# A change to a kernel

A Trainium2 kernel in Tile for eight cores. Each change is traced through the code before it is run; then its result is given, and at the end why.

## The inputs

From the reference program:

~~~python
D_MODEL = 1024
BATCH = 1
SEQ = 1024
DEPTH = 1
HEAD_DIM = 64
ATTN_HEADS = 8
ATTN_KV_HEADS = 2
ATTN_GROUP = ATTN_HEADS // ATTN_KV_HEADS
WINDOW = 128
ATTN_WIDTH = ATTN_HEADS * HEAD_DIM
ATTN_KV_WIDTH = ATTN_KV_HEADS * HEAD_DIM
RET_HEADS = 4
RET_HEAD_DIM = 128
RET_WIDTH = RET_HEADS * RET_HEAD_DIM
RET_CHUNK = 128
PEER_HEADS = 8
PEER_N_KEYS = 128
PEER_N_EXPERTS = PEER_N_KEYS * PEER_N_KEYS
PEER_QUERY_DIM = 256
PEER_HALF_DIM = PEER_QUERY_DIM // 2
PEER_TOPK = 16
PEER_BLOCK = 128
DEEPNORM_ALPHA = (2 * DEPTH) ** 0.25
DEEPNORM_BETA = (8 * DEPTH) ** -0.25
LN_EPS = 1e-5
GN_EPS = 1e-5
IN_SPLITS = (ATTN_WIDTH, ATTN_KV_WIDTH, ATTN_KV_WIDTH, RET_WIDTH, RET_WIDTH, RET_WIDTH, RET_WIDTH, D_MODEL, D_MODEL)
IN_WIDTH = sum(IN_SPLITS)
V_COLUMN_GROUPS = (2, 5)
kernel_name = "hybrid_swa_retention_peer_deepnorm"
_drawn_inputs = setup_float32
def setup_float32(seed: int = 0) -> dict:
    key = jax.random.key(0)
    ks = jax.random.split(key, 16)
    f32 = jnp.float32
    def normal(k, shape, scale):
        return jax.random.normal(k, shape, f32) * scale
    col_scale = np.concatenate([np.full((w,), DEEPNORM_BETA if i in V_COLUMN_GROUPS else 1.0, np.float32)
                                for i, w in enumerate(IN_SPLITS)])
    return {
        "x": normal(ks[0], (BATCH, SEQ, D_MODEL), 1.0),
        "w_in": normal(ks[1], (DEPTH, D_MODEL, IN_WIDTH), D_MODEL ** -0.5) * jnp.asarray(col_scale),
        "attn_sinks": normal(ks[2], (DEPTH, ATTN_HEADS), 0.5),
        "ret_gn_gain": 1.0 + normal(ks[3], (DEPTH, RET_WIDTH), 0.02),
        "w_attn_branch": normal(ks[4], (DEPTH, ATTN_WIDTH, D_MODEL), DEEPNORM_BETA * ATTN_WIDTH ** -0.5),
        "w_ret_branch": normal(ks[5], (DEPTH, RET_WIDTH, D_MODEL), DEEPNORM_BETA * RET_WIDTH ** -0.5),
        "w_out": normal(ks[6], (DEPTH, D_MODEL, D_MODEL), DEEPNORM_BETA * D_MODEL ** -0.5),
        "ln_mix_gain": 1.0 + normal(ks[7], (DEPTH, D_MODEL), 0.02),
        "ln_mix_bias": normal(ks[8], (DEPTH, D_MODEL), 0.02),
        "w_peer_query": normal(ks[9], (DEPTH, D_MODEL, PEER_HEADS * PEER_QUERY_DIM), D_MODEL ** -0.5),
        "peer_sub_keys": normal(ks[10], (DEPTH, 2, PEER_N_KEYS, PEER_HALF_DIM), PEER_HALF_DIM ** -0.5),
        "peer_down": normal(ks[11], (DEPTH, PEER_N_EXPERTS, D_MODEL), D_MODEL ** -0.5),
        "peer_up": normal(ks[12], (DEPTH, PEER_N_EXPERTS, D_MODEL), DEEPNORM_BETA),
        "ln_ffn_gain": 1.0 + normal(ks[13], (DEPTH, D_MODEL), 0.02),
        "ln_ffn_bias": normal(ks[14], (DEPTH, D_MODEL), 0.02),
    }
def setup_float32(seed=0):
    import zlib
    import numpy as np
    out = dict(_drawn_inputs(seed))
    spreads = {}
    factors = {'attn_sinks': 4.683, 'ret_gn_gain': 5.16, 'ln_ffn_gain': 2.741, 'ln_ffn_bias': 2.873}
    for name, (base, spread) in spreads.items():
        noise = np.random.default_rng([zlib.crc32(name.encode()), seed]).standard_normal(out[name].shape)
        drawn = base * np.exp(spread * noise) if base else spread * noise
        out[name] = __import__('jax').numpy.asarray(drawn.astype(out[name].dtype))
    for name, factor in factors.items():
        out[name] = (out[name] * factor).astype(out[name].dtype)
    return out
def setup_inputs():
    return {k: jnp.asarray(v).astype(jnp.bfloat16) for k, v in setup_float32(0).items()}
~~~

## The kernel

This version passes the check below.

~~~python
import contextlib
import ml_dtypes
import numpy as np
import concourse.bass as bass
import concourse.tile as tile
from concourse import mybir
AF = mybir.ActivationFunctionType
ALU = mybir.AluOpType
AX = mybir.AxisListType
BF = mybir.dt.bfloat16
FH = mybir.dt.float16
F32 = mybir.dt.float32
U32 = mybir.dt.uint32
GRP = [list(range(8))]
ALPHA = 2.0 ** 0.25
EPS = 1e-5
def input_shard_spec():
    return {}
def _tables():
    h = np.arange(4, dtype=np.float64)
    lg = np.log1p(-(2.0 ** (-5.0 - h)))
    pos = np.arange(128, dtype=np.float64)
    diff = pos[None, :] - pos[:, None]
    dec = np.where(diff >= 0, np.exp(np.maximum(diff, 0)[None] * lg[:, None, None]), 0.0)
    decT = dec.transpose(1, 0, 2)
    kd = np.exp((127.0 - pos)[:, None] * lg[None, :])
    kd = np.repeat(kd[:, :, None], 128, axis=2)
    qd = np.exp((pos + 1.0)[None, :] * lg[:, None])
    qd = np.broadcast_to(qd[None], (128, 4, 128))
    tab = np.stack([decT, kd, qd], axis=1).astype(np.float16)
    w = np.zeros((8, 128, 28), np.float32)
    for c in range(8):
        for m in range(c):
            w[c, :, m * 4:m * 4 + 4] = np.exp(128.0 * (c - 1 - m) * lg)[None, :]
    dist = (np.arange(128)[:, None] + 128) - np.arange(256)[None, :]
    ok = (dist >= 0) & (dist < 128)
    nd = np.zeros((8, 128, 256), np.float32)
    for c in range(8):
        v = ok & ((np.arange(256)[None, :] >= 128) | (c > 0))
        nd[c] = np.where(v, -dist, -1e30)
    blk = (np.arange(128)[:, None] // 8 == np.arange(128)[None, :] // 8).astype(np.float32) / 1024.0
    sel = np.zeros((128, 24), np.float16)
    p = np.arange(128)
    sel[p, p // 16] = 1.0
    sel[p, 8 + p % 16] = 1.0
    return tab, w, nd.astype(ml_dtypes.bfloat16), blk, sel
def kernel(tc, ins, outs):
    nc = tc.nc
    out = outs[0]
    tab_np, w_np, nd_np, blk_np, sel_np = _tables()
    t_tab = nc.inline_tensor(tab_np, name="t_tab")
    t_w = nc.inline_tensor(w_np.astype(np.float16), name="t_w")
    t_nd = nc.inline_tensor(nd_np, name="t_nd")
    t_blk = nc.inline_tensor(blk_np, name="t_blk")
    t_sel = nc.inline_tensor(sel_np, name="t_sel")
    t_id = nc.inline_tensor(np.eye(128).astype(ml_dtypes.bfloat16), name="t_id")
    t_idh = nc.inline_tensor(np.eye(128).astype(np.float16), name="t_idh")
    io_np = np.broadcast_to(np.arange(128)[:, None], (128, 16)).astype(np.float16).reshape(1, 2048)
    t_io = nc.inline_tensor(io_np.copy(), name="t_io")
    NH = 3
    NS = 2
    NC = 8 - NH
    ND = 8 - NS
    x_d = ins["x"]
    win = ins["w_in"][0].rearrange("(k p) n -> p k n", p=128)
    pid = nc.sync.partition_id()
    prev = (pid + 7) % 8
    V, S, G, T, D = nc.vector, nc.scalar, nc.gpsimd, nc.tensor, nc.sync
    with tc.sbuf_pool(name="c", bufs=1) as gp, \
         tc.tile_pool(name="dr", bufs=1, space=bass.MemoryType.DRAM) as dp, \
         tc.psum_pool(name="pq", bufs=1) as pq, \
         tc.manual_schedule(), contextlib.ExitStack() as es:
        es1 = contextlib.ExitStack()
        cp = es1.enter_context(tc.sbuf_pool(name="p1", bufs=1))
        def ps(dt=F32, shape=(128, 512)):
            return pq.tile(list(shape), dt, name="ps", tag="ps", bufs=7)
        ident = gp.tile([128, 128], BF, name="ident")
        S.dma_start(out=ident[:], in_=t_id[:, :])
        xall = cp.tile([128, 8, 1024], BF, name="xall", tag="w16")
        D.dma_start(out=xall[:, 0, :], in_=x_d[0, 0:128, :])
        winA = cp.tile([128, 8, 352], BF, name="winA", tag="winA")
        D.dma_start(out=winA[:], in_=win[:, :, bass.ds(pid * 352, 352)])
        for b in range(1, 8):
            D.dma_start(out=xall[:, b, :], in_=x_d[0, b * 128:(b + 1) * 128, :])
        xp = cp.tile([128, 1024], BF, name="xp", tag="xp")
        D.dma_start(out=xp[:], in_=x_d[0, bass.ds(prev * 128, 128), :])
        wkv = cp.tile([128, 8, 256], BF, name="wkv", tag="wkv")
        D.dma_start(out=wkv[:], in_=win[:, :, 512:768])
        winB = cp.tile([128, 8, 256], BF, name="winB", tag="wB")
        D.dma_start(out=winB[:], in_=win[:, :, bass.ds(pid * 256 + 2816, 256)])
        identh = gp.tile([128, 128], FH, name="identh")
        D.dma_start(out=identh[:], in_=t_idh[:, :])
        tab3 = cp.tile([128, 3, 512], FH, name="tab3")
        D.dma_start(out=tab3[:], in_=t_tab[:, :, :, :].rearrange("p a h t -> p a (h t)"))
        nd = cp.tile([128, 256], BF, name="nd")
        D.dma_start(out=nd[:], in_=t_nd[bass.ds(pid, 1), :, :].rearrange("a p f -> (a p) f"))
        wts = cp.tile([128, 7, 4], FH, name="wts")
        D.dma_start(out=wts[:].rearrange("p m h -> p (m h)"), in_=t_w[bass.ds(pid, 1), :, :].rearrange("a p f -> (a p) f"))
        sink = cp.tile([128, 8], BF, name="sink")
        D.dma_start(out=sink[:], in_=ins["attn_sinks"][0:1, :].to_broadcast([128, 8]))
        gng = cp.tile([128, 512], BF, name="gng")
        D.dma_start(out=gng[:], in_=ins["ret_gn_gain"][0:1, :].to_broadcast([128, 512]))
        xc = cp.tile([128, 1024], BF, name="xc")
        D.dma_start(out=xc[:], in_=x_d[0, bass.ds(pid * 128, 128), :])
        lgr = cp.tile([16, 128], BF, name="lgr")
        D.dma_start(out=lgr[0:8, :], in_=ins["ln_mix_gain"][0].rearrange("(k p) -> k p", p=128))
        D.dma_start(out=lgr[8:16, :], in_=ins["ln_mix_bias"][0].rearrange("(k p) -> k p", p=128))
        sub = cp.tile([128, 2, 128], BF, name="sub")
        D.dma_start(out=sub[:], in_=ins["peer_sub_keys"][0].rearrange("a n d -> n a d"))
        wab = cp.tile([128, 4, 1024], BF, name="wab")
        D.dma_start(out=wab[:], in_=ins["w_attn_branch"][0].rearrange("(k p) n -> p k n", p=128))
        mhalf = gp.tile([128, 8], F32, name="mhalf")
        V.memset(mhalf[:], -0.5)
        hsA = cp.tile([128, 8, 352], FH, name="hsA", tag="hsA")
        hsB = cp.tile([128, 8, 256], FH, name="hsB")
        hA = cp.tile([128, 8, 352], FH, name="hA")
        hB = cp.tile([128, 8, 256], FH, name="hB")
        ckv = cp.tile([128, 512], BF, name="ckv")
        ckva = cp.tile([128, 8, 512], BF, name="ckva")
        x1T = gp.tile([128, 8, 128], FH, name="x1T")
        x1A = gp.tile([128, 8, 8, 128], FH, name="x1A")
        with tc.collective(replica_groups=GRP, shared_outs=[hA[:], hB[:], ckva[:], x1A[:]], sems=4) as cc:
            xT = cp.tile([128, 8, 1024], BF, name="xT", tag="xT16")
            def tx(b):
                pt = ps(BF, (128, 8, 128))
                for k in range(8):
                    T.transpose(pt[:, k, :], xall[:, b, k * 128:(k + 1) * 128], ident[:])
                V.tensor_copy(xT[:, :, b * 128:(b + 1) * 128], pt[:])
            def mm_b(b, eng):
                p = ps()
                for k in range(8):
                    T.matmul(p[:, :256], xT[:, k, b * 128:(b + 1) * 128], winB[:, k, :], start=(k == 0), stop=(k == 7))
                eng(hsB[:, b, :], p[:, :256])
            tx(0)
            for b in range(8):
                if b < 7:
                    tx(b + 1)
                p = ps()
                for k in range(8):
                    T.matmul(p[:, :352], xT[:, k, b * 128:(b + 1) * 128], winA[:, k, :], start=(k == 0), stop=(k == 7))
                S.copy(hsA[:, b, :], p[:, :352])
            cc.remote_dma_broadcast_einops(hA[:], hsA[:], remote_sem=cc.sems[0], rearrange="R p S x -> S p R x")
            cc.wait_inc(cc.sems[0], 16, acquire=[hA[:]])
            fa = hA[:].rearrange("p r c -> p (r c)")
            fb = hB[:].rearrange("p r c -> p (r c)")
            wrb = cp.tile([128, 4, 1024], BF, name="wrb")
            S.copy(wrb[0:1, 0, 0:1], hsA[0:1, 7, 0:1])
            for h in range(2):
                D.dma_start(out=wrb[:, h * 2:h * 2 + 2, :],
                            in_=ins["w_ret_branch"][0].rearrange("(k p) n -> p k n", p=128)[:, h * 2:h * 2 + 2, :])
            idS = cp.tile([128, 8, 128], BF, name="idS")
            for h in range(8):
                V.tensor_scalar(idS[:, h, :], ident[:], 2.0 ** (-(h + 1)), None, op0=ALU.mult)
            nsk = cp.tile([128, 8], F32, name="nsk")
            V.tensor_scalar(nsk[:], sink[:], -1.0, None, op0=ALU.mult)
            xpT = cp.tile([128, 8, 128], BF, name="xpT")
            pt = ps(BF, (128, 8, 128))
            for k in range(8):
                T.transpose(pt[:, k, :], xp[:, k * 128:(k + 1) * 128], ident[:])
            V.tensor_copy(xpT[:], pt[:])
            mm_b(0, V.tensor_copy)
            kaT = cp.tile([128, 256], FH, name="kaT")
            vp = cp.tile([128, 128], FH, name="vp")
            p = ps()
            for k in range(8):
                T.matmul(p[:, 0:128], wkv[:, k, 0:128], xpT[:, k, :], start=(k == 0), stop=(k == 7))
            for k in range(8):
                T.matmul(p[:, 128:256], xpT[:, k, :], wkv[:, k, 128:256], start=(k == 0), stop=(k == 7))
            S.copy(kaT[:, 0:128], p[:, 0:128])
            S.copy(vp[:], p[:, 128:256])
            pt = ps(BF, (128, 8, 128))
            T.transpose(pt[:, 0, 0:16], lgr[:], ident[0:16, 0:16])
            for a in range(2):
                T.transpose(pt[:, 1 + a, :], sub[:, a, :], ident[:])
            lgc = cp.tile([128, 16], F32, name="lgc")
            skT = gp.tile([128, 2, 128], BF, name="skT")
            S.copy(lgc[:], pt[:, 0, 0:16])
            S.copy(skT[:], pt[:, 1:3, :])
            mm_b(1, V.tensor_copy)
            qv = cp.tile([128, 4, 2, 64], FH, name="qv")
            V.tensor_copy(qv[:], fa[:, 0:512].rearrange("p (g m d) -> p m g d", g=2, m=4))
            kdec = cp.tile([128, 512], FH, name="kdec")
            V.tensor_tensor(kdec[:], fa[:, 1280:1792], tab3[:, 1, :], op=ALU.mult)
            vr = fa[:, 1792:2304]
            pt = ps(FH, (128, 8, 128))
            for m in range(4):
                T.transpose(pt[:, m, :], qv[:, m].rearrange("p g d -> p (g d)"), identh[:])
            T.transpose(pt[:, 4, :], fa[:, 512:640], identh[:])
            qaT = cp.tile([128, 4, 128], FH, name="qaT")
            S.mul(qaT[:], pt[:, 0:4, :], 0.125)
            V.tensor_copy(kaT[:, 128:256], pt[:, 4, :])
            pc = ps()
            for h in range(4):
                T.matmul(pc[:, h * 128:(h + 1) * 128], kdec[:, h * 128:(h + 1) * 128], vr[:, h * 128:(h + 1) * 128], start=True, stop=True)
            V.tensor_copy(ckv[:].rearrange("p (e h) -> p h e", h=4), pc[:].rearrange("p (h e) -> p h e", h=4))
            cc.remote_dma_broadcast_einops(ckva[:], ckv[:], remote_sem=cc.sems[2], repeat="R p f -> S p R f")
            cc.wait_inc(cc.sems[2], 16, acquire=[ckva[:]])
            wo = cp.tile([128, 8, 1024], BF, name="wo", tag="w16")
            wov = ins["w_out"][0].rearrange("(k p) n -> p k n", p=128)
            V.tensor_copy(wo[0:1, 0, 0:1], ckv[0:1, 0:1])
            for h in range(4):
                D.dma_start(out=wo[:, h * 2:h * 2 + 2, :], in_=wov[:, h * 2:h * 2 + 2, :])
            wq = [gp.tile([128, 2, 2048], BF, name="wq%d" % q, tag="w8%d" % q) for q in range(4)]
            for k in range(2):
                D.dma_start(out=wq[k // 2][:, k % 2, :], in_=ins["w_peer_query"][0, k * 128:(k + 1) * 128, :])
            ptr = ps(FH, (128, 8, 128))
            for h in range(4):
                T.transpose(ptr[:, h, :], fa[:, 768 + h * 128:768 + (h + 1) * 128], identh[:])
            for h in range(4):
                T.transpose(ptr[:, 4 + h, :], fa[:, 1280 + h * 128:1280 + (h + 1) * 128], identh[:])
            qrT = cp.tile([128, 4, 128], FH, name="qrT")
            V.tensor_scalar(qrT[:], ptr[:, 0:4, :], 128.0 ** -0.5, None, op0=ALU.mult)
            krT = cp.tile([128, 4, 128], FH, name="krT")
            S.copy(krT[:], ptr[:, 4:8, :])
            mm_b(2, V.tensor_copy)
            mx = cp.tile([128, 8], F32, name="mx")
            nmx = cp.tile([128, 8], F32, name="nmx")
            pr = cp.tile([128, 8, 256], FH, name="pr", tag="pr")
            sums = cp.tile([128, 8], F32, name="sums")
            psc = []
            for hp in range(4):
                g = hp // 2
                p = ps()
                for j in range(2):
                    hd = hp * 2 + j
                    T.matmul(p[:, j * 256:(j + 1) * 256], idS[:, hd, :], nd[:], start=True, stop=False)
                    T.matmul(p[:, j * 256:(j + 1) * 256], qaT[g * 64:(g + 1) * 64, hd % 4, :],
                             kaT[g * 64:(g + 1) * 64, :], start=False, stop=True)
                psc.append(p)
            for hp in range(4):
                h2 = slice(hp * 2, hp * 2 + 2)
                V.tensor_reduce(mx[:, h2], psc[hp][:].rearrange("p (a s) -> p a s", a=2), axis=AX.X, op=ALU.max)
                V.scalar_tensor_tensor(nmx[:, h2], mx[:, h2], -1.0, nsk[:, h2], op0=ALU.mult, op1=ALU.min)
                for j in range(2):
                    hd = hp * 2 + j
                    S.activation(pr[:, hd, :], psc[hp][:, j * 256:(j + 1) * 256], AF.Exp, bias=nmx[:, hd:hd + 1],
                                 accum_out=sums[:, hd:hd + 1])
            tg = cp.tile([128, 512], FH, name="tg")
            S.activation(tg[:], fa[:, 2304:2816], AF.Tanh, scale=0.5)
            qrD = cp.tile([128, 4, 128], FH, name="qrD")
            V.tensor_tensor(qrD[:].rearrange("p h t -> p (h t)"), qrT[:].rearrange("p h t -> p (h t)"), tab3[:, 2, :], op=ALU.mult)
            pS = ps()
            for h in range(4):
                T.matmul(pS[:, h * 128:(h + 1) * 128], krT[:, h, :], qrT[:, h, :], start=True, stop=True)
            rP = cp.tile([128, 4, 128], FH, name="rP")
            V.tensor_tensor(rP[:].rearrange("p h t -> p (h t)"), pS[:], tab3[:, 0, :], op=ALU.mult)
            ckv4 = ckva[:].rearrange("p m (e h) -> p m e h", h=4)
            V.tensor_tensor(ckv4[:, 0:7], ckv4[:, 0:7], wts[:].unsqueeze(2).to_broadcast([128, 7, 128, 4]), op=ALU.mult)
            mm_b(3, V.tensor_copy)
            mm_b(4, S.copy)
            prT = cp.tile([128, 16, 128], FH, name="prT", tag="winA")
            pav = ps()
            for q4 in range(2):
                p = ps(FH, (128, 8, 128))
                for j in range(8):
                    hd, s = (q4 * 8 + j) // 2, j % 2
                    T.transpose(p[:, j, :], pr[:, hd, s * 128:(s + 1) * 128], identh[:])
                V.tensor_copy(prT[:, q4 * 8:(q4 + 1) * 8, :], p[:])
                mm_b(5 + q4, S.copy)
            mm_b(7, S.copy)
            cc.remote_dma_broadcast_einops(hB[:], hsB[:], remote_sem=cc.sems[1], rearrange="R p S x -> S p R x")
            cc.wait_inc(cc.sems[1], 16, acquire=[hB[:]])
            S.copy(wq[1][0:1, 0, 0:1], hsB[0:1, 7, 0:1])
            for k in range(2, 8):
                D.dma_start(out=wq[k // 2][:, k % 2, :], in_=ins["w_peer_query"][0, k * 128:(k + 1) * 128, :])
            lng = cp.tile([128, 1024], BF, name="lng")
            D.dma_start(out=lng[:], in_=ins["ln_mix_gain"][0:1, :].to_broadcast([128, 1024]))
            lnb = cp.tile([128, 1024], BF, name="lnb")
            D.dma_start(out=lnb[:], in_=ins["ln_mix_bias"][0:1, :].to_broadcast([128, 1024]))
            dsrc = ins["peer_down"][0].rearrange("(i j) d -> j i d", j=128)
            dst0 = cp.tile([128, 4, 1024], BF, name="dst0", tag="xT16")
            for q in range(2):
                D.dma_start(out=dst0[:, q * 2:q * 2 + 2, :], in_=dsrc[:, bass.ds(pid * 16 + q * 2, 2), :])
            for hd in range(8):
                kv = hd // 4
                for s in range(2):
                    va = vp[:, kv * 64:(kv + 1) * 64] if s == 0 else fa[:, 640 + kv * 64:640 + (kv + 1) * 64]
                    T.matmul(pav[:, hd * 64:(hd + 1) * 64], prT[:, hd * 2 + s, :], va, start=(s == 0), stop=(s == 1))
            esk = cp.tile([128, 8], F32, name="esk")
            V.tensor_tensor(esk[:], nmx[:], nsk[:], op=ALU.subtract)
            S.activation(esk[:], esk[:], AF.Exp)
            V.tensor_tensor(sums[:], sums[:], esk[:], op=ALU.add)
            rsum = cp.tile([128, 8], F32, name="rsum")
            V.reciprocal(rsum[:], sums[:])
            attn = cp.tile([128, 8, 64], FH, name="attn")
            V.tensor_tensor(attn[:], pav[:].rearrange("p (h d) -> p h d", h=8),
                            rsum[:].unsqueeze(2).to_broadcast([128, 8, 64]), op=ALU.mult)
            gsil = cp.tile([128, 512], F32, name="gsil")
            V.scalar_tensor_tensor(gsil[:], tg[:], 1.0, fa[:, 2304:2816], op0=ALU.add, op1=ALU.mult)
            V.scalar_tensor_tensor(gsil[:], gsil[:], 0.5, gng[:], op0=ALU.mult, op1=ALU.mult)
            pro = ps()
            for h in range(4):
                hs = slice(h * 128, (h + 1) * 128)
                T.matmul(pro[:, hs], rP[:, h, :], vr[:, hs], start=True, stop=False)
                for m in range(7):
                    T.matmul(pro[:, hs], qrD[:, h, :], ckv4[:, m, :, h], start=False, stop=(m == 6))
            aT = cp.tile([128, 8, 128], FH, name="aT")
            af = attn[:].rearrange("p h d -> p (h d)")
            pt = ps(FH, (128, 8, 128))
            for c in range(4):
                T.transpose(pt[:, c, :], af[:, c * 128:(c + 1) * 128], identh[:])
            S.mul(aT[:, 0:4, :], pt[:, 0:4, :], 0.5)
            st = cp.tile([128, 4, 6], F32, name="st")
            mv = cp.tile([128, 4, 2], F32, name="mv")
            for h in range(4):
                V.bn_stats(st[:, h, :], pro[:, h * 128:(h + 1) * 128])
            for h in range(4):
                V.bn_aggr(mv[:, h, :], st[:, h, :])
            rstd = cp.tile([128, 4], F32, name="rstd")
            V.tensor_scalar(rstd[:], mv[:, :, 1], EPS, None, op0=ALU.add)
            G.tensor_tensor(rstd[:], rstd[:], mhalf[:, 0:4], op=ALU.pow)
            th = cp.tile([128, 2, 1024], FH, name="th", tag="pr")
            tab = cp.tile([128, 2, 1024], FH, name="tab", tag="hsA")
            ta, tb = tab[:, 0, :], tab[:, 1, :]
            for hf in range(2):
                S.activation(tab[:, :, hf * 512:(hf + 1) * 512],
                             fb.rearrange("p (a f) -> p a f", a=2)[:, :, hf * 512:(hf + 1) * 512], AF.Tanh, scale=0.5)
            rn = cp.tile([128, 512], F32, name="rn")
            ret = cp.tile([128, 512], FH, name="ret")
            for h in range(4):
                hs = slice(h * 128, (h + 1) * 128)
                V.scalar_tensor_tensor(rn[:, hs], pro[:, hs], mv[:, h, 0:1], gsil[:, hs], op0=ALU.subtract, op1=ALU.mult)
            for h in range(4):
                hs = slice(h * 128, (h + 1) * 128)
                V.tensor_scalar(ret[:, hs], rn[:, hs], rstd[:, h:h + 1], None, op0=ALU.mult)
            pa = [ps(), ps()]
            for hf in range(2):
                for c in range(4):
                    T.matmul(pa[hf][:], aT[:, c, :], wab[:, c, hf * 512:(hf + 1) * 512], start=(c == 0), stop=(c == 3))
            pt = ps(FH, (128, 8, 128))
            for c in range(4):
                T.transpose(pt[:, c, :], ret[:, c * 128:(c + 1) * 128], identh[:])
            S.mul(aT[:, 4:8, :], pt[:, 0:4, :], 0.5)
            mg = cp.tile([128, 1024], FH, name="mg")
            mgT = cp.tile([128, 8, 128], FH, name="mgT")
            for hf in range(2):
                fs = slice(hf * 512, (hf + 1) * 512)
                V.scalar_tensor_tensor(th[:, 0, fs], ta[:, fs], 1.0, pa[hf][:], op0=ALU.add, op1=ALU.mult)
            pb = [ps(), ps()]
            for hf in range(2):
                for c in range(4):
                    T.matmul(pb[hf][:], aT[:, 4 + c, :], wrb[:, c, hf * 512:(hf + 1) * 512], start=(c == 0), stop=(c == 3))
            for hf in range(2):
                fs = slice(hf * 512, (hf + 1) * 512)
                V.scalar_tensor_tensor(th[:, 1, fs], tb[:, fs], 1.0, pb[hf][:], op0=ALU.add, op1=ALU.mult)
                V.tensor_tensor(mg[:, fs], th[:, 0, fs], th[:, 1, fs], op=ALU.add)
                p = ps(FH, (128, 8, 128))
                for c in range(4):
                    T.transpose(p[:, c, :], mg[:, (hf * 4 + c) * 128:(hf * 4 + c + 1) * 128], identh[:])
                S.copy(mgT[:, hf * 4:hf * 4 + 4, :], p[:, 0:4, :])
            pz = [ps(), ps()]
            for hf in range(2):
                for c in range(8):
                    T.matmul(pz[hf][:], mgT[:, c, :], wo[:, c, hf * 512:(hf + 1) * 512], start=(c == 0), stop=(c == 7))
            z1 = cp.tile([128, 1024], F32, name="z1", tag="wB")
            s6 = cp.tile([128, 2, 6], F32, name="s6")
            for hf in range(2):
                fs = slice(hf * 512, (hf + 1) * 512)
                V.scalar_tensor_tensor(z1[:, fs], xc[:, fs], ALPHA, pz[hf][:], op0=ALU.mult, op1=ALU.add)
                V.bn_stats(s6[:, hf, :], z1[:, fs])
            m2 = cp.tile([128, 2], F32, name="m2")
            V.bn_aggr(m2[:], s6[:])
            r1 = cp.tile([128, 1], F32, name="r1")
            V.tensor_scalar(r1[:], m2[:, 1:2], EPS, None, op0=ALU.add)
            G.tensor_tensor(r1[:], r1[:], mhalf[:, 0:1], op=ALU.pow)
            nb = cp.tile([128, 1], F32, name="nb")
            V.scalar_tensor_tensor(nb[:], m2[:, 0:1], -1.0, r1[:], op0=ALU.mult, op1=ALU.mult)
            x1n = cp.tile([128, 1024], FH, name="x1n")
            S.activation(x1n[:, 512:1024], z1[:, 512:1024], AF.Identity, scale=r1[:], bias=nb[:])
            V.tensor_scalar(x1n[:, 0:512], z1[:, 0:512], m2[:, 0:1], r1[:], op0=ALU.subtract, op1=ALU.mult)
            for o in range(2):
                p = ps(FH, (128, 8, 128))
                for c in range(4):
                    T.transpose(p[:, c, :], x1n[:, (o * 4 + c) * 128:(o * 4 + c + 1) * 128], identh[:])
                for c in range(4):
                    k = o * 4 + c
                    if c < 2 + (o == 0):
                        V.tensor_scalar(x1T[:, k, :], p[:, c, :], lgc[:, k:k + 1], lgc[:, 8 + k:9 + k], op0=ALU.mult, op1=ALU.add)
                    else:
                        S.activation(x1T[:, k, :], p[:, c, :], AF.Identity, scale=lgc[:, k:k + 1], bias=lgc[:, 8 + k:9 + k])
            cc.remote_dma_broadcast_einops(x1A[:], x1T[:], remote_sem=cc.sems[3], repeat="R p k t -> S p R k t")
            cc.wait_inc(cc.sems[3], 16, acquire=[x1A[:]])
        x1h = gp.tile([128, 1024], FH, name="x1h")
        G.tensor_tensor(x1h[:], x1n[:], lng[:], op=ALU.mult)
        G.tensor_tensor(x1h[:], x1h[:], lnb[:], op=ALU.add)
        io = gp.tile([128, 128, 16], FH, name="io")
        blk = gp.tile([128, 128], F32, name="blk")
        gb2 = gp.tile([128, 2, 128], BF, name="gb2")
        sel = gp.tile([128, 24], FH, name="sel")
        x1p = gp.tile([128, 8, 128], FH, name="x1p")
        pk3 = gp.tile([128, 3, 8, 16], FH, name="pk3")
        pT = gp.tile([128, 3, 128], FH, name="pT")
        x1d = dp.tile([128, 1024], FH, name="x1d")
        ed = dp.tile([128, 8, 16], U32, name="ed")
        gd = dp.tile([128, 8, 16], F32, name="gd")
        qT = cp.tile([128, 16, 128], FH, name="qT", tag="wkv")
        hs_ = gp.tile([128, 16, 128], F32, name="hs_", tag="hs")
        def query(h):
            p = ps()
            for j in range(2):
                for k in range(8):
                    T.matmul(p[:, j * 128:(j + 1) * 128], wq[k // 2][:, k % 2, (h * 2 + j) * 128:(h * 2 + j + 1) * 128], x1T[:, k, :],
                             start=(k == 0), stop=(k == 7))
            S.copy(qT[:, h * 2:h * 2 + 2, :], p[:, 0:256].rearrange("p (a t) -> p a t", a=2))
        def score(h):
            p = ps()
            for j in range(2):
                T.matmul(p[:, j * 128:(j + 1) * 128], qT[:, h * 2 + j, :], skT[:, j, :], start=True, stop=True)
            S.copy(hs_[:, h * 2:h * 2 + 2, :], p[:, 0:256].rearrange("p (a t) -> p a t", a=2))
        query(0)
        for h in range(1, 8):
            query(h)
            score(h - 1)
        score(7)
        dwT = [gp.tile([128, 4, 8, 128], BF, name="dwT%d" % q, tag="w8%d" % q) for q in range(4)]
        def trans(i, src):
            p = ps(BF, (128, 8, 128))
            for k in range(8):
                T.transpose(p[:, k, :], src[:, k * 128:(k + 1) * 128], ident[:])
            S.copy(dwT[i // 4][:, i % 4, :, :], p[:])
        for i in range(4):
            trans(i, dst0[:, i, :])
        es1.close()
        p2 = es.enter_context(tc.sbuf_pool(name="p2", bufs=1, reuse_waits="tile"))
        act = p2.tile([128, 16, NC, 128], FH, name="act")
        uw = p2.tile([128, 16, 1024], BF, name="uw")
        grv = [p2.tile([128, 8, 256], FH, name="grv%d" % c) for c in range(ND)]
        yrv = [p2.tile([128, 8, 128], BF, name="yrv%d" % c, tag="yrv", bufs=ND) for c in range(ND)]
        orw = [p2.tile([128, 8, 128], BF, name="orv%d" % c) for c in range(ND, 8)]
        orv = [t[:, :, 0:128].bitcast(BF) for t in grv] + [t[:] for t in orw]
        es3 = contextlib.ExitStack()
        p3 = es3.enter_context(tc.sbuf_pool(name="p3", bufs=1, reuse_waits="tile"))
        dst = []
        def load_down(q):
            t = p3.tile([128, 2, 1024], BF, name="dst%d" % q, tag="dst", bufs=3)
            D.dma_start(out=t[:], in_=dsrc[:, bass.ds(pid * 16 + 4 + q * 2, 2), :])
            dst.append(t)
        for q in range(3):
            load_down(q)
        def down(i):
            for hf in range(2):
                p = ps()
                for k in range(8):
                    T.matmul(p[:, 0:64 * NC], dwT[i // 4][:, i % 4, k, :], x1A[:, hf * 4:(hf + 1) * 4, k, 0:16 * NC],
                             start=(k == 0), stop=(k == 7))
                S.activation(act[:, i].rearrange("p c (r t) -> p r c t", r=8)[:, hf * 4:hf * 4 + 4],
                             p[:, 0:64 * NC].rearrange("p (r c t) -> p r c t", r=4, c=NC), AF.Gelu)
        hv = p3.tile([128, 16, 16], F32, name="hv")
        hi = p3.tile([128, 16, 16], U32, name="hi")
        def top16(rows, vals, idxs):
            for r, v in zip(rows, vals):
                V.max(v[:, 0:8], r)
            for r, v, x in zip(rows, vals, idxs):
                V.max_index(x[:, 0:8], v[:, 0:8], r)
            for r, v in zip(rows, vals):
                V.match_replace(r, v[:, 0:8], r, -3e38)
            for r, v in zip(rows, vals):
                V.max(v[:, 8:16], r)
            for r, v, x in zip(rows, vals, idxs):
                V.max_index(x[:, 8:16], v[:, 8:16], r)
        for sg in range(0, 16, 2):
            top16([hs_[:, sg + u, :] for u in range(2)], [hv[:, sg + u, :] for u in range(2)], [hi[:, sg + u, :] for u in range(2)])
        cand = p3.tile([128, 8, 112], F32, name="cand")
        hv4 = hv[:].rearrange("p (h a) s -> p h a s", a=2)
        V.tensor_tensor(cand[:, :, 0:64].rearrange("p h (a b) -> p h a b", a=4),
                        hv4[:, :, 0, 0:4].unsqueeze(3).to_broadcast([128, 8, 4, 16]),
                        hv4[:, :, 1, :].unsqueeze(2).to_broadcast([128, 8, 4, 16]), op=ALU.add)
        V.tensor_tensor(cand[:, :, 64:112].rearrange("p h (a b) -> p h a b", a=12),
                        hv4[:, :, 0, 4:16].unsqueeze(3).to_broadcast([128, 8, 12, 4]),
                        hv4[:, :, 1, 0:4].unsqueeze(2).to_broadcast([128, 8, 12, 4]), op=ALU.add)
        D.dma_start(out=x1d[:], in_=x1h[:])
        D.dma_start(out=x1p[:], in_=x1d[:].flatten().rearrange("(c p f) -> p c f", c=8, p=128))
        D.dma_start(out=io[:].rearrange("p a b -> p (a b)"), in_=t_io[0:1, :].to_broadcast([128, 2048]))
        D.dma_start(out=sel[:], in_=t_sel[:, :])
        D.dma_start(out=blk[:], in_=t_blk[:, :])
        for a, nm in ((0, "ln_ffn_gain"), (1, "ln_ffn_bias")):
            D.dma_start(out=gb2[:, a, :], in_=ins[nm][0].rearrange("(q f) -> q f", q=8).unsqueeze(0).to_broadcast([16, 8, 128]))
        def step(i):
            if i < 6:
                trans(4 + 2 * i, dst[i][:, 0, :])
                trans(5 + 2 * i, dst[i][:, 1, :])
                if i + 3 < 6:
                    load_down(i + 3)
            down(i)
        for i in range(3):
            step(i)
        usrc = ins["peer_up"][0].rearrange("(i j) d -> j i d", j=128)[:, bass.ds(pid * 16, 16), :]
        for b4 in range(4):
            D.dma_start(out=uw[:, b4 * 4:(b4 + 1) * 4, :], in_=usrc[:, b4 * 4:(b4 + 1) * 4, :])
        step(3)
        hie = gp.tile([128, 16, 16, 16], FH, name="hie", tag="hs")
        for a in range(2):
            S.copy(hie[:, a * 8:a * 8 + 8], hi[:].rearrange("p (h a) s -> p a h s", a=2)[:, a].unsqueeze(3).to_broadcast([128, 8, 16, 16]))
        tv = p3.tile([128, 8, 16], F32, name="tv")
        ti = p3.tile([128, 8, 16], U32, name="ti")
        for h in range(0, 8, 2):
            top16([cand[:, h + u, :] for u in range(2)], [tv[:, h + u, :] for u in range(2)], [ti[:, h + u, :] for u in range(2)])
        gt = p3.tile([128, 8, 16], F32, name="gt")
        V.tensor_tensor(gt[:], tv[:], tv[:, :, 0:1].to_broadcast([128, 8, 16]), op=ALU.subtract)
        step(4)
        S.activation(gt[:], gt[:], AF.Exp)
        step(5)
        step(6)
        ab = p3.tile([128, 4, 128], U32, name="ab")
        tif = ti[:].rearrange("p h k -> p (h k)")
        V.tensor_scalar(ab[:, 0, :], tif, 4, None, op0=ALU.logical_shift_right)
        V.tensor_scalar(ab[:, 1, :], tif, 15, None, op0=ALU.bitwise_and)
        V.tensor_scalar(ab[:, 2, :], tif, 2, None, op0=ALU.logical_shift_right)
        V.tensor_scalar(ab[:, 3, :], tif, 3, None, op0=ALU.bitwise_and)
        abf = p3.tile([128, 4, 128], F32, name="abf")
        V.tensor_copy(abf[:], ab[:])
        lo = p3.tile([128, 128], F32, name="lo")
        V.tensor_scalar(lo[:], abf[:, 0, :], 3.5, None, op0=ALU.is_gt)
        V.scalar_tensor_tensor(abf[:, 2, :], abf[:, 2, :], -12.0, abf[:, 0, :], op0=ALU.add, op1=ALU.subtract)
        V.tensor_tensor(abf[:, 3, :], abf[:, 3, :], abf[:, 1, :], op=ALU.subtract)
        V.tensor_tensor(abf[:, 2:4, :], abf[:, 2:4, :], lo[:].unsqueeze(1).to_broadcast([128, 2, 128]), op=ALU.mult)
        abh = p3.tile([128, 2, 8, 16], FH, name="abh")
        V.tensor_tensor(abh[:].rearrange("p a h k -> p a (h k)"), abf[:, 0:2, :], abf[:, 2:4, :], op=ALU.add)
        oh = p3.tile([128, 16, 16, 16], FH, name="oh")
        V.tensor_tensor(oh[:], abh[:].rearrange("p a h k -> p (a h) k").unsqueeze(2).to_broadcast([128, 16, 16, 16]),
                        io[:, 0:16, :].unsqueeze(1).to_broadcast([128, 16, 16, 16]), op=ALU.is_equal)
        V.tensor_tensor(oh[:], oh[:], hie[:], op=ALU.mult)
        for w in (8, 4, 2):
            V.tensor_tensor(oh[:, :, 0:w, :], oh[:, :, 0:w, :], oh[:, :, w:2 * w, :], op=ALU.add)
        V.tensor_tensor(pk3[:, 0:2].rearrange("p a h k -> p (a h) k"), oh[:, :, 0, :], oh[:, :, 1, :], op=ALU.add)
        ef = p3.tile([128, 8, 16], F32, name="ef")
        V.scalar_tensor_tensor(ef[:], pk3[:, 0], 128.0, pk3[:, 1], op0=ALU.mult, op1=ALU.add)
        eu = p3.tile([128, 8, 16], U32, name="eu")
        V.tensor_copy(eu[:], ef[:])
        D.dma_start(out=ed[:], in_=eu[:])
        gs = p3.tile([128, 8], F32, name="gs")
        V.tensor_reduce(gs[:], gt[:], axis=AX.X, op=ALU.add)
        V.reciprocal(gs[:], gs[:])
        V.tensor_tensor(gt[:], gt[:], gs[:].unsqueeze(2).to_broadcast([128, 8, 16]), op=ALU.mult)
        D.dma_start(out=gd[:], in_=gt[:])
        V.tensor_copy(pk3[:, 2], gt[:])
        step(7)
        pt = ps(FH, (128, 8, 128))
        for a in range(3):
            T.transpose(pt[:, a, :], pk3[:, a].rearrange("p h k -> p (h k)"), identh[:])
        V.tensor_copy(pT[:], pt[:, 0:3, :])
        es3.close()
        p4 = es.enter_context(tc.sbuf_pool(name="p4", bufs=1, reuse_waits="tile"))
        with tc.collective(replica_groups=GRP, shared_outs=[t[:] for t in grv + yrv + orw], sems=24) as cc:
            xr, ei, gc, acc = {}, {}, {}, {}
            for c in range(NC, 8):
                cs = slice(c * 16, (c + 1) * 16)
                ei[c] = p4.tile([128, 16], U32, name="ei%d" % c)
                D.dma_start(out=ei[c][:], in_=ed[cs].rearrange("t h k -> h t k"))
                gc[c] = p4.tile([128, 16], F32, name="gc%d" % c)
                D.dma_start(out=gc[c][:], in_=gd[cs].rearrange("t h k -> h t k"))
                xr[c] = p4.tile([128, 1024], FH, name="xr%d" % c, tag="xr", bufs=2)
                D.dma_start(out=xr[c][:], in_=x1d[cs, :].unsqueeze(0).to_broadcast([8, 16, 1024]))
                acc[c] = p4.tile([128, 16], F32, name="acc%d" % c)
                V.memset(acc[c][:], 0.0)
            gbuf = {}
            ring = []
            def gather(c, k, up_row):
                t = ring.pop(0)
                G.indirect_dma_start(out=t, out_offset=None, in_=ins["peer_up" if up_row else "peer_down"][0],
                                     in_offset=bass.IndirectOffsetOnAxis(ap=ei[c][:, k:k + 1], axis=0))
                if up_row:
                    rows.append((c, k, t, slot[0]))
                else:
                    gbuf[c, k] = t
            rows = []
            wd, spb, last = {}, {}, {}
            zrow = p4.tile([1, 128], FH, name="zrow")
            V.memset(zrow[:], 0.0)
            def spread(c):
                V.tensor_tensor(gl[c][:], gl[c][:], gc[c][:], op=ALU.mult)
                wd[c] = p4.tile([128, 16, 16], FH, name="wd%d" % c)
                V.tensor_tensor(wd[c][:], gl[c][:].unsqueeze(2).to_broadcast([128, 16, 16]),
                                sel[:, 8:24].unsqueeze(1).to_broadcast([128, 16, 16]), op=ALU.mult)
            def sparse_up(c, k, t):
                if k == 0:
                    spb[c] = pq.tile([128, 512], F32, name="sp", tag="sp", bufs=1)
                    T.matmul(spb[c][:, 0:128], identh[0:1, :], zrow[:], start=True, stop=False)
                for j in range(8):
                    T.matmul(spb[c][:, j * 16:(j + 1) * 16], t[:, j * 128:(j + 1) * 128], wd[c][:, k, :],
                             start=False, stop=(k == 15 and j == 7))
                ring.append(t)
                if k == 15:
                    ysb[c] = p4.tile([128, 128], FH, name="ysb", tag="ysb", bufs=1)
                    S.copy(ysb[c][:].rearrange("p (t j) -> p j t", j=8), spb.pop(c)[:, 0:128].rearrange("p (j t) -> p j t", j=8))
                    fs[c] = max(slot[0] + 1, ND * 2)
            ysb, fs = {}, {c: 2 * c + 3 for c in range(ND)}
            def sparse(lag):
                while rows and rows[0][3] <= slot[0] - lag and rows[0][0] in wd and done[rows[0][0]] + 2 <= slot[0]:
                    c, k, t, _ = rows.pop(0)
                    sparse_up(c, k, t)
            def more(tag):
                t = gp.tile([128, 4, 1024], BF, name="gring_" + tag, tag=tag)
                ring.extend(t[:, q, :] for q in range(4))
            def dot(c, k):
                t = gbuf.pop((c, k))
                ring.append(t)
                pd = p4.tile([128, 1024], FH, name="pd", tag="pd", bufs=3)
                if k % 3 == 2 if c == NC else k % 8 == 7:
                    V.scalar_tensor_tensor(pd[:], t, 1.0, xr[c][:], op0=ALU.mult, op1=ALU.mult, accum_out=acc[c][:, k:k + 1])
                else:
                    V.tensor_tensor(pd[:], t, xr[c][:], op=ALU.mult)
                    S.activation(pd[:], pd[:], AF.Copy, accum_out=acc[c][:, k:k + 1])
            gl, Ls, pw = {}, {}, {}
            def weigh_gelu(c):
                gl[c] = p4.tile([128, 16], F32, name="gl", tag="gl", bufs=2)
                S.activation(gl[c][:], acc[c][:], AF.Gelu)
            def weigh_mask(c):
                V.tensor_tensor(gl[c][:], gl[c][:], gc[c][:], op=ALU.mult)
                Ls[c] = p4.tile([128, 8, 16], FH, name="L", tag="L", bufs=2)
                V.tensor_tensor(Ls[c][:], gl[c][:].unsqueeze(1).to_broadcast([128, 8, 16]),
                                sel[:, 0:8].unsqueeze(2).to_broadcast([128, 8, 16]), op=ALU.mult)
            def weigh_mm(c):
                pw[c] = ps()
                T.matmul(pw[c][:, 0:16], Ls.pop(c)[:].rearrange("p h k -> p (h k)"), sel[:, 8:24], start=True, stop=True)
            def weigh_put(c):
                V.tensor_copy(pT[:, 2, c * 16:(c + 1) * 16], pw.pop(c)[:, 0:16])
            AB = {}
            def onehot(c):
                A = p4.tile([128, 128, 16], FH, name="A", tag="A", bufs=2)
                B = p4.tile([128, 128, 16], FH, name="B", tag="B", bufs=2)
                ts_ = slice(c * 16, (c + 1) * 16)
                bc = lambda a: pT[:, a, ts_].unsqueeze(1).to_broadcast([128, 128, 16])
                V.tensor_tensor(A[:], io[:], bc(0), op=ALU.is_equal)
                V.tensor_tensor(A[:], A[:], bc(2), op=ALU.mult)
                V.tensor_tensor(B[:], io[:], bc(1), op=ALU.is_equal)
                AB[c] = (A, B)
            def gates(c):
                A, B = AB.pop(c)
                gs_ = p4.tile([128, 8, 16, 16], FH, name="gs_", tag="gs_", bufs=2)
                gv = gs_[:].rearrange("p r i t -> p (r i) t")
                for t4 in range(4):
                    p = ps()
                    for j in range(4):
                        t = t4 * 4 + j
                        T.matmul(p[:, j * 128:(j + 1) * 128], B[:, :, t], A[:, :, t], start=True, stop=True)
                    S.copy(gv[:, :, t4 * 4:(t4 + 1) * 4], p[:].rearrange("p (t i) -> p i t", t=4))
                cc.remote_dma_broadcast_einops(grv[c][:], gs_[:].rearrange("p r i t -> p r (i t)"),
                                               remote_sem=cc.sems[c], rearrange="R p S x -> S p R x")
                cc.wait_inc(cc.sems[c], 16, acquire=[grv[c][:]])
            def mult(c, i0=0, i1=16):
                a = act[:, i0:i1, c % NC, :].rearrange("p i (r t) -> p i r t", r=8)
                g = grv[c][:].rearrange("p r (i t) -> p i r t", i=16)[:, i0:i1]
                if c < NC:
                    V.tensor_tensor(a, a, g, op=ALU.mult)
                else:
                    S.copy(a, g)
            ups = {}
            def up(c, dh):
                if dh == 0:
                    ups[c] = p4.tile([128, 1024], BF, name="part", tag="part", bufs=2)
                p, part = ps(), ups[c]
                ds_ = slice(dh * 512, (dh + 1) * 512)
                for i in range(16):
                    T.matmul(p[:], act[:, i, c % NC, :], uw[:, i, ds_], start=(i == 0), stop=(i == 15))
                (S.copy if dh == 0 else V.tensor_copy)(part[:, ds_], p[:])
                if dh:
                    cc.remote_dma_broadcast_einops(yrv[c][:], part[:], remote_sem=cc.sems[8 + c],
                                                   rearrange="R (S t) (c f) -> S (t c) R f", sizes=dict(c=8))
                    cc.wait_inc(cc.sems[8 + c], 16, acquire=[yrv[c][:]])
            fin = {}
            def fin_sum(c):
                if c >= ND:
                    p = ps(FH, (128, 8, 128))
                    fin[c] = {"p": p[:, 0, :]}
                    T.transpose(p[:, 0, :], ysb[c][:], identh[:])
                    return
                p = ps()
                fin[c] = {"p": p[:, 0:128]}
                for r in range(8):
                    T.matmul(p[:, 0:128], ident[:], yrv[c][:, r, :], start=(r == 0), stop=(r == 7))
            def fin_z(c):
                f = fin[c]
                f["z"] = p4.tile([128, 128], F32, name="z", tag="z", bufs=2)
                sq = p4.tile([128, 128], F32, name="sq", tag="sq", bufs=1)
                f["ss"] = p4.tile([128, 2], F32, name="ss", tag="ss", bufs=2)
                V.scalar_tensor_tensor(f["z"][:], x1p[:, c, :], ALPHA, f["p"], op0=ALU.mult, op1=ALU.add,
                                       accum_out=f["ss"][:, 0:1])
                V.scalar_tensor_tensor(sq[:], f["z"][:], 1.0, f["z"][:], op0=ALU.mult, op1=ALU.mult, accum_out=f["ss"][:, 1:2])
            def fin_mean(c):
                fin[c]["pm"] = ps()
                T.matmul(fin[c]["pm"][:, 0:2], blk[:], fin[c]["ss"][:], start=True, stop=True)
            def fin_var(c):
                f = fin[c]
                f["mm"] = p4.tile([128, 2], F32, name="mm", tag="mm", bufs=2)
                V.tensor_copy(f["mm"][:], f["pm"][:, 0:2])
                f["vr"] = p4.tile([128, 1], F32, name="vr_", tag="vr_", bufs=2)
                V.scalar_tensor_tensor(f["vr"][:], f["mm"][:, 0:1], f["mm"][:, 0:1], f["mm"][:, 1:2], op0=ALU.mult, op1=ALU.subtract)
                V.tensor_scalar(f["vr"][:], f["vr"][:], -1.0, EPS, op0=ALU.mult, op1=ALU.add)
                G.tensor_tensor(f["vr"][:], f["vr"][:], mhalf[:, 0:1], op=ALU.pow)
            def fin_out(c):
                f = fin.pop(c)
                z = f["z"]
                V.tensor_scalar(z[:], z[:], f["mm"][:, 0:1], f["vr"][:], op0=ALU.subtract, op1=ALU.mult)
                V.tensor_tensor(z[:], z[:], gb2[:, 0, :], op=ALU.mult)
                ob = p4.tile([128, 128], BF, name="ob", tag="ob", bufs=2)
                V.tensor_tensor(ob[:], z[:], gb2[:, 1, :], op=ALU.add)
                cc.remote_dma_broadcast_einops(orv[c], ob[:], remote_sem=cc.sems[16 + c], repeat="R p f -> S p R f")
                cc.wait_inc(cc.sems[16 + c], 16, acquire=[orv[c]])
                D.dma_start(out=out[0].flatten().rearrange("(r c p f) -> c p r f", r=8, c=8, p=128)[c], in_=orv[c])
            todo = [(c, k) for c in range(NC, 8) for k in range(16)]
            gq = [(c, k, False) for c, k in todo] + [(c, k, True) for c in range(ND, 8) for k in range(16)]
            done = {}
            slot = [-1]
            def feed(n):
                for _ in range(n):
                    if gq and ring:
                        gather(*gq.pop(0))
            def dots(n):
                for _ in range(n):
                    if todo and todo[0] in gbuf:
                        c, k = todo.pop(0)
                        dot(c, k)
                        if k == 15:
                            done[c] = slot[0]
            more("hs")
            more("w80")
            more("w81")
            feed(7)
            onehot(0)
            onehot(1)
            step(8)
            step(9)
            gates(0)
            step(10)
            dots(2)
            feed(2)
            gates(1)
            dots(1)
            feed(2)
            step(11)
            more("w82")
            onehot(2)
            step(12)
            dots(3)
            feed(3)
            gates(2)
            onehot(3)
            mult(0, 0, 13)
            step(13)
            dots(2)
            feed(4)
            step(14)
            gates(3)
            step(15)
            more("w83")
            dots(1)
            mult(0, 13, 16)
            dots(4)
            feed(4)
            for s_ in range(24):
                slot[0] = s_
                c, dh = s_ // 2, s_ % 2
                if dh and c + 1 < ND:
                    mult(c + 1)
                for q in sorted(fs):
                    if s_ == fs[q] + 1:
                        fin_z(q)
                    elif s_ == fs[q] + 2:
                        fin_var(q)
                    elif s_ == fs[q] + 3:
                        fin_out(q)
                dots(2)
                if s_ == 0:
                    onehot(4)
                for k in list(done):
                    if k >= ND:
                        if s_ == done[k] + 1:
                            spread(k)
                        continue
                    if s_ == done[k] + 1:
                        weigh_mask(k)
                    if s_ == done[k] + 3:
                        weigh_put(k)
                        onehot(k)
                dots(2)
                if c < ND:
                    up(c, dh)
                feed(4)
                sparse(2 if c < ND else 0)
                if s_ == 2:
                    gates(4)
                for k in list(done):
                    if s_ == done[k]:
                        weigh_gelu(k)
                    elif k < ND and s_ == done[k] + 2:
                        weigh_mm(k)
                    elif k < ND and s_ == done[k] + 4:
                        gates(k)
                for q in sorted(fs):
                    if s_ == fs[q]:
                        fin_sum(q)
                    elif s_ == fs[q] + 1:
                        fin_mean(q)
            assert not (gq or rows or fin or todo) and len(fs) == 8
~~~

## The check

Each version is built for the chip and then run in the instruction-level simulator with its race detector on. The run must end, and the outputs must be finite and agree with the reference within bounds. A version can fail by a data race, a semaphore race, a deadlock, NaN or inf, wrong values, a read of memory that it has not written, or a refusal by the build. The simulator fills memory that was never written with NaN and refuses most reads of bytes that still belong to an earlier tile. Tile gives a tile its slot at its first write; tiles of one tag take their slots in the order in which the code first writes them, while other ready work may be reordered; a deadlock over slots is found when the kernel is built.

## Change 1, to the kernel above

~~~diff
--- before.py
+++ after.py
@@ -118,7 +118,7 @@
         ckv = cp.tile([128, 512], BF, name="ckv")
         ckva = cp.tile([128, 8, 512], BF, name="ckva")
         x1T = gp.tile([128, 8, 128], FH, name="x1T")
-        x1A = gp.tile([128, 8, 8, 128], FH, name="x1A")
+        x1A = gp.tile([128, 8, 8, 128], FH, name="x1A", tag="x16")
         with tc.collective(replica_groups=GRP, shared_outs=[hA[:], hB[:], ckva[:], x1A[:]], sems=4) as cc:
             xT = cp.tile([128, 8, 1024], BF, name="xT", tag="xT16")
             def tx(b):
@@ -589,9 +589,9 @@
                 while rows and rows[0][3] <= slot[0] - lag and rows[0][0] in wd and done[rows[0][0]] + 2 <= slot[0]:
                     c, k, t, _ = rows.pop(0)
                     sparse_up(c, k, t)
-            def more(tag):
-                t = gp.tile([128, 4, 1024], BF, name="gring_" + tag, tag=tag)
-                ring.extend(t[:, q, :] for q in range(4))
+            def more(tag, n=4):
+                t = gp.tile([128, n, 1024], BF, name="gring_" + tag, tag=tag)
+                ring.extend(t[:, q, :] for q in range(n))
             def dot(c, k):
                 t = gbuf.pop((c, k))
                 ring.append(t)
@@ -691,10 +691,9 @@
             def fin_out(c):
                 f = fin.pop(c)
                 z = f["z"]
-                V.tensor_scalar(z[:], z[:], f["mm"][:, 0:1], f["vr"][:], op0=ALU.subtract, op1=ALU.mult)
-                V.tensor_tensor(z[:], z[:], gb2[:, 0, :], op=ALU.mult)
+                V.scalar_tensor_tensor(z[:], z[:], f["mm"][:, 0:1], gb2[:, 0, :], op0=ALU.subtract, op1=ALU.mult)
                 ob = p4.tile([128, 128], BF, name="ob", tag="ob", bufs=2)
-                V.tensor_tensor(ob[:], z[:], gb2[:, 1, :], op=ALU.add)
+                V.scalar_tensor_tensor(ob[:], z[:], f["vr"][:], gb2[:, 1, :], op0=ALU.mult, op1=ALU.add)
                 cc.remote_dma_broadcast_einops(orv[c], ob[:], remote_sem=cc.sems[16 + c], repeat="R p f -> S p R f")
                 cc.wait_inc(cc.sems[16 + c], 16, acquire=[orv[c]])
                 D.dma_start(out=out[0].flatten().rearrange("(r c p f) -> c p r f", r=8, c=8, p=128)[c], in_=orv[c])
@@ -744,10 +743,11 @@
             gates(3)
             step(15)
             more("w83")
+            more("x16", 8)
             dots(1)
             mult(0, 13, 16)
             dots(4)
-            feed(4)
+            feed(6)
             for s_ in range(24):
                 slot[0] = s_
                 c, dh = s_ // 2, s_ % 2
@@ -776,7 +776,7 @@
                 dots(2)
                 if c < ND:
                     up(c, dh)
-                feed(4)
+                feed(6)
                 sparse(2 if c < ND else 0)
                 if s_ == 2:
                     gates(4)
~~~

### Trace

Step 1. The diff, in order.
- `x1A` gets `tag="x16"` in `gp` (bufs=1); shape unchanged, 8·8·128·2 = 16384 bytes per partition.
- `more(tag, n=4)` takes a row count; the tile is `[128, n, 1024]` BF.
- `fin_out` goes from three V operations to two `scalar_tensor_tensor`, on `z`, `mm`, `vr`, `gb2`, `ob`.
- `more("x16", 8)` is added after `more("w83")`: 8·1024·2 = 16384 bytes, ring 20 → 28 rows.
- `feed(4)` becomes `feed(6)` once before the slot loop and once in every slot. This moves `gq`, `rows`, `sparse`, `fs`, through `sparse` the slots at which tiles of tags `ysb`, `sp` are written, and through `fs` those of tags `z`, `ss`, `mm`, `vr_`, `ob`.

Step 2. Does the new ring tile overwrite `x1A` while it is read? The readers of `x1A` are the matmuls of `down(i)`, the last in `step(15)`, which is printed before `more("x16", 8)`. The remote writes into `x1A` are covered by `cc.wait_inc(cc.sems[3], 16, acquire=[x1A[:]])`, before the first `down`. The first write of the new tile is a gather, which takes the slot after all accessors of `x1A`. The rows join the ring's tail, so no earlier gather on G needs them. Both tiles are exactly 16384 bytes, so the pool does not grow. Closed by `step(15)` standing above the new line.

Step 3. Is the new `fin_out` the same function, with legal operands? Before: (z−mean)·rstd·gain+bias. Now: (z−mean)·gain into `z`, then z·`vr`+bias into `ob`. These agree up to rounding. `mm[:, 0:1]` and `vr` are `[128,1]` F32 scalars in SBUF, `gb2` is SBUF BF, and every operand starts at partition 0. `vr` comes from the G `pow` in `fin_var`, one slot earlier, and Tile orders the V read behind it. Closed.

Step 4. Gathers and dots, counted by hand. `gq` holds 48 down rows then 32 up rows. Before the loop the feeds are 7, 2, 2, 3, 4, 6 = 24 and the dots 2, 1, 3, 2, 1, 4 = 13.
- In each slot: two `dots(2)`, then `feed(6)`, then `sparse`.
- Dots after slot s: 13+4(s+1). c=5 ends (16) in slot 0, c=6 (32) in slot 4, c=7 (48) in slot 8. So `done` = {5:0, 6:4, 7:8}.
- Gathers after slot s: 24+6(s+1). At slot 3 this is 48, all down rows.
- Up rows after slots 4, 5, 6, 7, 8, 9: 6, 12, 18, 24, 30, 32.

Does the ring run dry? After slot 3, 48−29 = 19 rows are held and 9 are free. Slot 4: 9+4−6 = 7. Slot 5: 5. Slot 6: 3 after the feed, then sparse returns rows. It never runs dry, so the counts stand.

Step 5. When do the sparse sums end? The condition is `rows[0][3] <= slot[0] - lag`, `in wd`, and `done[...] + 2 <= slot[0]`, with lag 2 for s<12.
- `spread(6)` is at slot 5. From slot 6 the rows of slot 4 go (k=0..5), at slot 7 k=6..11, at slot 8 k=12..15. So c=6 closes in slot 8 and `fs[6] = max(9, 12) = 12`.
- `spread(7)` is at slot 9. At slot 10 the rows gathered up to slot 8 go (k=0..13); at slot 11 the last two, gathered in slot 9. So `fs[7] = max(12, 12) = 12`.

All lists empty, so the final assert is not the failure. In the kernel before the change, feeds of 4 put up row 16 at slot 10 and row 32 at slot 14. Sparse ends at slots 12 and 14, giving `fs[6]` = 13 and `fs[7]` = 15.

Step 6. Is `ysb` (bufs=1) still sufficient? `ysb[6]` is copied in slot 8 and read by the transpose of `fin_sum(6)` in slot 12. `ysb[7]` is first written by `S.copy` in slot 11, so S must wait for T's transpose of slot 12. T's work in between is `fin_sum(4)` and `fin_mean(4)`, which need no S instruction behind that copy. S stalls, but engine by engine this is not a cycle. `sp` (bufs=1) is free by slot 10, since `spb[6]` is copied in slot 8.

Step 7. Are two `z` tiles enough? `fs` is {0:3, 1:5, 2:7, 3:9, 4:11, 5:13, 6:12, 7:12}. `fin_z(q)` writes `z` at fs+1; `fin_out(q)` reads it last at fs+3.
- Slot 12, `sorted(fs)`: q=3 `fin_out(3)`, releasing z3; q=4 `fin_z(4)`, so z4 is live.
- Slot 13: q=4 `fin_var(4)`; q=6 `fin_z(6)`, so z6 takes the second slot; q=7 `fin_z(7)`, a third `z` while z4 and z6 are both live.
- Slot 14: q=4 `fin_out(4)`, the last reader of z4.

The first write of z7 is the V `scalar_tensor_tensor` of `fin_z(7)`. It needs the slot of z4 or z6. The last readers of z4 are V instructions of `fin_out(4)`, printed later on the same V queue; those of z6 are in slot 15, also V. In written order V stands at `fin_z(7)` and never reaches the instruction that would free it.

Step 8. Can reordering dissolve it? `fin_out(4)` depends on `fin_var(4)`, which precedes `fin_z(7)`, so a free scheduler could lift it. But the body runs under `tc.manual_schedule()`, whose name points to the written order being kept; its exact rule is not printed. The unchanged schedule is consistent with two buffers in written order: there `fs` of 5, 6, 7 is 13, 13, 15. At slot 14 `fin_out(4)` comes before `fin_z(5)` and `fin_z(6)`, and at slot 16 `fin_out(5)` and `fin_out(6)` precede `fin_z(7)`. Never more than two were live.

Step 9. Other tags, briefly. `ss` (bufs=2): ss4 is last read by `fin_mean(4)` in slot 12, on T, so slot 13 can take two. `mm` and `vr_` (bufs=2): at slot 14 `fin_out(4)` comes before `fin_var(6)` and `fin_var(7)`; `fin_var(5)` at slot 15 comes in sorted order before `fin_out(6)` while mm6 and mm7 are live. That is a second cycle of the same kind on V. `ob` is drained by a DMA and needs no later V instruction.

Step 10. Weighing. The riskiest memory change, `x1A` lending its bytes, is closed by `step(15)`. The faster feed brings `fs[6]` and `fs[7]` both to 12, and three `z` tiles are then wanted of two, with the release behind the waiting write on VectorE. The same happens for `mm` one slot later. The forecast is a slot deadlock, found when the kernel is built; the remaining doubt is how far the schedule may move V instructions.

Verdict before the run: it deadlocks (chance of passing: 8 in 100).

### Result

The version deadlocked.

~~~text
concourse.bass_interp.DeadlockException: Deadlock detected!
Tile z_2952 (needed by I-2955, InstTensorScalarPtr from kernel.py::677) is waiting for a slot of tag 'z' (without tag= or offset=, a tile's tag is its name) of pool 'p4' (bufs=2); all of that tag's slots are held by z_2930, z_2947.
If the tiles on a line above must be live at the same time, raise bufs= for their tag or give some of them another tag.
Core 0, ins I-2956, InstTensorScalarPtr from kernel.py::679 deadlocked waiting for instruction I-2955, InstTensorScalarPtr from kernel.py::677 to complete in instruction I-2956
Core 0, ins I-2969, InstMatmult from kernel.py::682 deadlocked waiting for instruction I-2956, InstTensorScalarPtr from kernel.py::679 to complete in instruction I-2969
Core 0, ins I-2969, InstMatmult from kernel.py::682 deadlocked waiting for instruction I-2955, InstTensorScalarPtr from kernel.py::677 to complete in instruction I-2969
Core 0, ins I-2970, InstTensorScalarPtr from kernel.py::694 deadlocked waiting for instruction I-2956, InstTensorScalarPtr from kernel.py::679 to start in instruction I-2970
Core 0, ins I-2972, InstTensorScalarPtr from kernel.py::696 deadlocked waiting for instruction I-2970, InstTensorScalarPtr from kernel.py::694 to complete in instruction I-2972
Core 0, ins I-2973, InstRemoteDMABroadcastHostgenTriggerAnt from kernel.py::697 deadlocked waiting for instruction I-2972, InstTensorScalarPtr from kernel.py::696 to complete in instruction I-2973
Core 0, ins I-2974, InstRemoteWaitInc from kernel.py::698 deadlocked waiting for instruction I-2973, InstRemoteDMABroadcastHostgenTriggerAnt from kernel.py::697 to complete in instruction I-2974
Core 0, ins I-2975, InstDMACopy from kernel.py::699 deadlocked waiting for instruction I-2974, InstRemoteWaitInc from kernel.py::698 to complete in instruction I-2975
[cut]
~~~

## Trying a fix

Step 7 found it: z_2952 is z7, held off by z_2930 (z4) and z_2947 (z6). The faster feed gives `fs` 12 twice. Step 9 names the next shortage: `mm` and `vr_` need three at slot 15. Third buffers keep the early sums.

~~~diff
--- before.py
+++ after.py
@@ -672,5 +672,5 @@
             def fin_z(c):
                 f = fin[c]
-                f["z"] = p4.tile([128, 128], F32, name="z", tag="z", bufs=2)
+                f["z"] = p4.tile([128, 128], F32, name="z", tag="z", bufs=3)
                 sq = p4.tile([128, 128], F32, name="sq", tag="sq", bufs=1)
                 f["ss"] = p4.tile([128, 2], F32, name="ss", tag="ss", bufs=2)
@@ -683,7 +683,7 @@
             def fin_var(c):
                 f = fin[c]
-                f["mm"] = p4.tile([128, 2], F32, name="mm", tag="mm", bufs=2)
+                f["mm"] = p4.tile([128, 2], F32, name="mm", tag="mm", bufs=3)
                 V.tensor_copy(f["mm"][:], f["pm"][:, 0:2])
-                f["vr"] = p4.tile([128, 1], F32, name="vr_", tag="vr_", bufs=2)
+                f["vr"] = p4.tile([128, 1], F32, name="vr_", tag="vr_", bufs=3)
                 V.scalar_tensor_tensor(f["vr"][:], f["mm"][:, 0:1], f["mm"][:, 0:1], f["mm"][:, 1:2], op0=ALU.mult, op1=ALU.subtract)
                 V.tensor_scalar(f["vr"][:], f["vr"][:], -1.0, EPS, op0=ALU.mult, op1=ALU.add)
~~~

At slot 13 z4, z6 and z7 fit; z5 follows `fin_out(4)` at slot 14. At slot 15 three `mm` and three `vr_` fit. `ss` needs only two, freed by `fin_mean`. The cost is about 576 bytes per partition, against some 3600 counted free. The single `ysb` still waits across engines without a cycle. A race hidden by the deadlock remains the main doubt. Chance of passing: 86 in 100.

The patched version passed the check.

The run confirms that the check passes with three buffers each for `z`, `mm` and `vr_`; the patched version was not run on a chip. The patch cures the fault and keeps `feed(6)` and the early sums, giving up only some bytes of `p4`. No run tested the `mm` and `vr_` lines alone. Spacing `fs[6]` and `fs[7]` two slots apart, as before the change, is another place to mend by the count, at the price of later sums; it was not run.

## Why change 1 failed

The deciding rule is that, under a written order, a slot cannot be released by an instruction that stands behind the waiting write on the same queue. The rule comes from the message and the code: the first operation of the blocked `fin_out` waits for an operation of `fin_z(7)` "to start". Before the change `fs` of 5, 6 and 7 was 13, 13 and 15, so a `fin_out` always came before a third `z`.

On a chip. The build stops while the instructions are being ordered, so no program exists and nothing reaches a chip.

The trace in hindsight. Step 7 decided it, and its recount of `fs` agrees with the code.

Step 10 is false in "The same happens for `mm` one slot later": `z` runs out in slot 13, `mm` in slot 15 as step 9 says, so two slots later.

Step 8 rested on the name of `tc.manual_schedule()`; the line with "to start" settles that written Vector order held here.

Step 9's second cycle, over `mm` and `vr_`, was not run, since `z` stopped the build first; the patched version has three of each, so it is absent there. Its closing of `ss` holds: `fin_mean(4)` frees the slot in slot 12, and the patched version passed with two. It also passed with the single `ysb`, as step 6 expected.

To carry over. When a change moves the slot in which a producer finishes, in a slot-scheduled loop under a written order, recompute the stage slots of every item and count, in written order, how many tiles of each stage tag are live at each first write. A tag deadlocks if every slot that the waiting write could take is freed only by an instruction that stands behind that write on the same queue, or that waits for one that does.
